# A change to a kernel

A Trainium2 kernel in Tile. Each change is traced through the code before it is run; then its result is given, and at the end why.

## The inputs

From the reference program:

~~~python
D_MODEL = 1024
BATCH = 1
SEQ = 256
DEPTH = 2
CHUNK = 64
Q_BLOCK = 128
EPS = 1e-6
MAX_OFFSET = 4096
HG_HEADS = 4
HG_DK = 128
HG_DV = 128
HG_WIDTH = HG_HEADS * HG_DV
MLA_HEADS = 8
MLA_NOPE = 64
MLA_ROPE = 32
MLA_V = 64
MLA_Q_LORA = 384
MLA_KV_LORA = 256
MLA_DQK = MLA_NOPE + MLA_ROPE
MLA_WIDTH = MLA_HEADS * MLA_V
ROPE_BASE = 10000.0
N_EXPERTS = 16
N_GROUPS = 4
EXPERTS_PER_GROUP = N_EXPERTS // N_GROUPS
TOPK_GROUPS = 1
TOP_K = 2
D_EXPERT = 512
IN_SIZES = (HG_HEADS * HG_DK,
            HG_HEADS * HG_DK,
            HG_HEADS * HG_DV,
            HG_WIDTH,
            MLA_Q_LORA,
            MLA_KV_LORA,
            MLA_ROPE,
            2 * D_MODEL)
IN_COLS = int(sum(IN_SIZES))
IN_SPLITS = tuple(int(v) for v in np.cumsum(IN_SIZES)[:-1])
kernel_name = "hybrid_hgrn2_mla_grouped_moe_adaln"
_drawn_inputs = setup_inputs
def setup_inputs(seed: int = 0) -> dict:
    key = jax.random.key(seed)
    ks = jax.random.split(key, 24)
    f32 = jnp.float32
    D = D_MODEL
    def nrm(k, shape, scale):
        return jax.random.normal(k, shape, f32) * scale
    positions = (jax.random.randint(ks[2], (BATCH, 1), 0, MAX_OFFSET, dtype=jnp.int32)
                 + jnp.arange(SEQ, dtype=jnp.int32)[None, :]).astype(jnp.int32)
    return {
        "x": nrm(ks[0], (BATCH, SEQ, D), 1.0),
        "c": nrm(ks[1], (BATCH, D), 1.0),
        "positions": positions,
        "ada_w": nrm(ks[3], (DEPTH, D, 6 * D), 0.5 * D ** -0.5),
        "ada_b": nrm(ks[4], (DEPTH, 6 * D), 0.02),
        "norm1_g": 1.0 + nrm(ks[5], (DEPTH, D), 0.02),
        "w_in": nrm(ks[6], (DEPTH, D, IN_COLS), D ** -0.5),
        "hg_lb_logits": nrm(ks[7], (DEPTH, HG_HEADS * HG_DK), 1.0),
        "hg_norm_g": 1.0 + nrm(ks[8], (DEPTH, HG_WIDTH), 0.02),
        "q_norm_g": 1.0 + nrm(ks[9], (DEPTH, MLA_Q_LORA), 0.02),
        "w_q_up": nrm(ks[10], (DEPTH, MLA_Q_LORA, MLA_HEADS * MLA_DQK), MLA_Q_LORA ** -0.5),
        "kv_norm_g": 1.0 + nrm(ks[11], (DEPTH, MLA_KV_LORA), 0.02),
        "w_kv_up": nrm(ks[12], (DEPTH, MLA_KV_LORA, MLA_HEADS * (MLA_NOPE + MLA_V)), MLA_KV_LORA ** -0.5),
        "w_br_a": nrm(ks[13], (DEPTH, HG_WIDTH, D), HG_WIDTH ** -0.5),
        "w_br_b": nrm(ks[14], (DEPTH, MLA_WIDTH, D), MLA_WIDTH ** -0.5),
        "w_out": nrm(ks[15], (DEPTH, D, D), D ** -0.5),
        "norm2_g": 1.0 + nrm(ks[16], (DEPTH, D), 0.02),
        "w_router": nrm(ks[17], (D, N_EXPERTS), D ** -0.5),
        "router_bias": nrm(ks[18], (N_EXPERTS,), 0.01),
        "w_gate": nrm(ks[19], (DEPTH, N_EXPERTS, D, D_EXPERT), D ** -0.5),
        "w_up": nrm(ks[20], (DEPTH, N_EXPERTS, D, D_EXPERT), D ** -0.5),
        "w_down": nrm(ks[21], (DEPTH, N_EXPERTS, D_EXPERT, D), D_EXPERT ** -0.5),
        "final_g": 1.0 + nrm(ks[22], (D,), 0.02),
    }
def setup_inputs(seed=0):
    import zlib
    import numpy as np
    out = dict(_drawn_inputs(seed))
    spreads = {}
    factors = {'norm1_g': 4.41,
     'hg_lb_logits': 3.821,
     'hg_norm_g': 3.752,
     'q_norm_g': 4.211,
     'kv_norm_g': 6.71,
     'final_g': 8.104,
     'norm2_g': 2.849}
    for name, (base, spread) in spreads.items():
        noise = np.random.default_rng([zlib.crc32(name.encode()), seed]).standard_normal(out[name].shape)
        drawn = base * np.exp(spread * noise) if base else spread * noise
        out[name] = __import__('jax').numpy.asarray(drawn.astype(out[name].dtype))
    for name, factor in factors.items():
        out[name] = (out[name] * factor).astype(out[name].dtype)
    return out
~~~

## The kernel

This version passes the check below. Parts that the changes do not touch are left out, as marked.

~~~python
from contextlib import ExitStack
import numpy as np
import concourse.bass as bass
import concourse.tile as tile
from concourse import mybir
from concourse._compat import with_exitstack
F32 = mybir.dt.float32
F32R = mybir.dt.float32r
U8 = mybir.dt.uint8
BF16 = mybir.dt.bfloat16
I32 = mybir.dt.int32
AF = mybir.ActivationFunctionType
ALU = mybir.AluOpType
AX = mybir.AxisListType
ENG = mybir.EngineType
P = 128
T = 256
NT = T // P
D = 1024
J = D // P
DEPTH = 2
EPS = 1e-6
HEADS = 4
LEVELS = (1, 2, 4, 8, 16, 32, 64)
MH = 8
NOPE = 64
ROPE = 32
DQK = NOPE + ROPE
MV = 64
QL = 384
KVL = 256
E = 16
NG = 4
CAP = 64
F = 512
FJ = F // P
IN_COLS = 4768
C_Q, C_F, C_V, C_HG, C_CQ, C_KV, C_KR, C_G = 0, 512, 1024, 1536, 2048, 2432, 2688, 2720
N_LAT = QL + KVL + ROPE
NW = 4
SEC = 8192
HALF = SEC // 2
QUART = SEC // 4
QD = D // 4
BIG = 1e30
MAGIC = 12582912.0
INV2PI = 0.15915494309189535
PI2_A, PI2_B, PI2_C = 6.28125, 0.0019350051879882812, 3.019916e-07
PI_F = 3.1415925
_VEC = [("ident", P), ("iota", CAP), ("mb", 64), ("swap", P), ("inv", 1), ("sgn", 1), ("four", 1), ("lt4", 16),
# ... lines 51 to 53 left out
_AT = {}
for _n, _w in _VEC:
    _AT[_n] = (sum(w for m, w in _VEC[:len(_AT)]), _w)
N_VEC = sum(w for _, w in _VEC)
N_MSK = P * (len(LEVELS) + 2)
SECTIONS = ("qf", "vg", "ga", "gb", "br", "out")
def _constants():
# ... lines 61 to 63 left out
    c["iota"] = np.tile(1 + np.arange(CAP), (P, 1))
# ... lines 65 to 72 left out
    c["lt4"] = np.tile((k[None, :] < k[:, None]).reshape(1, 16), (P, 1))
# ... lines 74 to 79 left out
def _rows(w, lead=0):
    *a, r, n = w.shape
    k = r // P
    w = w.reshape(*a, k, P, n)
    return np.moveaxis(w, -2, -3)
def _lay_out(v):
    parts, msk = _constants()
    def cols(a):
        a = a.reshape(-1, P)
        return a.T
# ... lines 90 to 98 left out
    def pick(*spans):
        return np.concatenate([w_in[..., a:b] for a, b in spans], axis=-1)
# ... lines 101 to 117 left out
    xT = np.moveaxis(v["x"][0].reshape(T, J, P), 0, 2).transpose(1, 0, 2)
# ... lines 119 to 122 left out
def _ap(t, dims):
    return bass.AP(tensor=t.tensor, offset=t.offset, ap=[t.ap[0]] + [list(d) for d in dims])
@with_exitstack
def trunk(ctx: ExitStack, tc: tile.TileContext, x, pos, vec_in, msk_in, lat_in, wb, wq_in, wkv_in, ada_in, we,
          out, stop=None):
    nc = tc.nc
    pe, ve, ac, gp = nc.tensor, nc.vector, nc.scalar, nc.gpsimd
    one = ctx.enter_context(tc.tile_pool(name="one", bufs=1))
    wk = ctx.enter_context(tc.tile_pool(name="wk", bufs=1))
    ps = ctx.enter_context(tc.tile_pool(name="ps", bufs=8, space=bass.MemoryType.PSUM))
    uid = [0]
    def nm(s):
        uid[0] += 1
        return f"{s}_{uid[0]}"
    def bank():
        return ps.tile([P, 512], F32, tag="bank", name=nm("bank"))
    def t2(name, shape=None, dt=F32):
        return wk.tile(shape or [P, 2, T], dt, tag="t2", bufs=6, name=nm(name))
    def solo(tag, shape, dt=F32):
        return wk.tile(shape, dt, tag=tag, bufs=1, name=nm(tag))
    def mm(o, l, r, start, stop):
        pe.matmul(o, l, r, start=start, stop=stop)
    size = {t: HALF for t in ("A0", "A1", "B0", "B1", "C0", "C1", "x0", "x1")}
    size.update(r0=QUART, r1=QUART, vm=QUART // 2, attn=QUART // 2)
    free = set(size) - {"vm", "attn"}
    blocked = {"B1", "C0", "C1", "x0", "x1"}
    held = {}
    def fetch(key, tag, src, at=0, cuts=1):
        assert tag in free, (key, tag)
        free.discard(tag)
        n = src.shape[-1]
        t = wk.tile([P, size[tag]], F32, tag=tag, bufs=1, name=nm("_".join(map(str, key)) + tag))
        o = t if len(src.shape) == 2 else t.rearrange("p (q n) -> p q n", n=n)
        for c in range(cuts):
            c = slice(c * n // cuts, (c + 1) * n // cuts)
            nc.sync.dma_start(o[..., c], src[..., c])
        held.setdefault(key, []).append((at, t, tag))
    vec = one.tile([P, N_VEC], F32, name="vec")
    nc.sync.dma_start(vec, vec_in)
    def v_(name, i=0, n=None):
        o, w = _AT[name]
        return vec[:, o + i:o + (i + n if n else w)]
    xT = one.tile([P, J, T], F32, name="xT")
    for j in range(0, J, 4):
        ac.dma_start(xT[:, j:j + 4, :], x[:, j:j + 4, :])
    posi = solo("vm", [P, T], I32)
    ac.dma_start(posi, bass.AP(tensor=pos.tensor, offset=pos.offset, ap=[[0, P], [1, T]]))
    msk = one.tile([P, len(LEVELS) + 1, P], U8, name="msk")
    ident, swap = v_("ident"), v_("swap")
    first = [(1, wk.tile([P, HALF], F32, tag="C0", bufs=1, name="sc1a"), 0),
             (1, wk.tile([P, HALF], F32, tag="C1", bufs=1, name="sc1b"), 2),
             (0, wk.tile([P, HALF], F32, tag="x0", bufs=1, name="sh1a"), 0),
             (0, wk.tile([P, HALF], F32, tag="x1", bufs=1, name="sh1b"), 2)]
    for i, t, q in first:
        nc.sync.dma_start(t.rearrange("p (q n) -> p q n", q=2), ada_in[0, i, q:q + 2].rearrange("q p n -> p q n"))
    ada_at = {0: [(0, 2), (0, 3), (0, 4), (0, 5), (1, 0), (1, 1)], 1: [(1, 2), (1, 3), (1, 4), (1, 5)]}
    todo, atodo, layer = [], [], [-1]
    for l in range(DEPTH):
        todo.append([("sec", l, n, h) for n in ("lat",) + SECTIONS for h in range(2)])
        todo.append([("moe", l, p, i, h) for p in range(E // 2) for i in range(3) for h in range(2)
                     if (p, i, h) != (0, 0, 0)])
    def issue():
        while todo and not todo[0]:
            todo.pop(0)
        for n, part in enumerate(todo[:2]):
            while part:
                key = part[0]
                if key[0] == "sec":
                    tags = ("A0", "A1", "B0") if key[2] in ("lat", "qf") else ("A0", "A1")
                elif key[1] > layer[0] or n and todo[0] and (todo[0][0][0] == "moe" or todo[0][0][2] in ("lat", "qf")):
                    break
                else:
                    tags = ("B0", "B1", "C0", "C1", "x0", "x1") + (() if n and todo[0] else ("A0", "A1"))
                s = [t for t in tags if t in free and t not in blocked]
                if not s:
                    break
                part.pop(0)
                if key[0] == "sec":
                    _, l, name, h = key
                    fetch(key, s[0], lat_in[l, h] if name == "lat" else wb[l, SECTIONS.index(name), h])
                else:
                    _, l, p, i, h = key
                    fetch(key[:4], s[0], we[l, p, i][:, h * HALF:(h + 1) * HALF], h * HALF,
                          cuts=2 if p == E // 2 - 1 else 1)
            if part and part[0][0] == "moe":
                break
        while atodo:
            key = atodo[0]
            tags = ("r0", "r1") if len(atodo) % 2 else ("B1",)
            if not free.issuperset(tags):
                break
            for n, t in enumerate(tags):
# ... lines 215 to 217 left out
    def early(l):
        at = 0
        for t in ("vm", "attn", "r1"):
            free.add(t)
            fetch(("moe", l, 0, 0), t, we[l, 0, 0][:, at:at + size[t]], at)
            at += size[t]
    def take(*key):
        return held[key][0][1]
    def done(*key):
        free.update(tag for _, _, tag in held.pop(key))
        issue()
    def spent(l, p, i, upto):
        keep = []
        for at, t, tag in held["moe", l, p, i]:
            if at + t.shape[1] <= upto:
                free.add(tag)
            else:
                keep.append((at, t, tag))
        held["moe", l, p, i] = keep
        issue()
    def own(*tags):
        for t in tags:
            assert t in free, t
            blocked.add(t)
    def disown(*tags):
        blocked.difference_update(tags)
        issue()
    def section(l, name):
        def cols(k, c):
            w = take("sec", l, name, c // 512).rearrange("p (k n) -> p k n", k=J)
            return w[:, k:k + 4, c % 512:c % 512 + P]
        return cols
    def expert(l, p, i, j, q, c0):
        n = F if i < 2 else D
        o = (2 * j + q) * n + c0
        at, t, _ = max((x for x in held["moe", l, p, i] if x[0] <= o), key=lambda x: x[0])
        return t[:, o - at:o - at + 512]
    ones = one.tile([P, P], F32, name="ones")
    gp.memset(ones, 1.0)
    epsb = one.tile([P, 1], F32, name="epsb")
    gp.memset(epsb, EPS)
    onesb = one.tile([P, P], BF16, name="onesb")
    gp.memset(onesb, 1.0)
    ca = one.tile([P, J], F32, name="ca")
    ac.activation(ca, v_("c"), AF.Silu)
    mod = [one.tile([P, 6, J], F32, name=f"mod{l}") for l in range(DEPTH)]
    def ada_sum(l, s, q, w, part):
        b = bank()
        for j in range(J):
            g = 32 * (j % 4)
            pe.matmul(b[g:g + 32, :QD], ca[:, j:j + 1].to_broadcast([P, 32]), w[:, j * QD:(j + 1) * QD],
                      start=j < 4, stop=j >= 4, tile_position=(0, g))
        ac.copy(part, b[:, :QD])
        return l, s, q, part, v_("four")
    def ada_finish(l, s, q, part, col):
        b = bank()
        for j in range(2):
            mm(b[:, j:j + 1], part[:, j * P:(j + 1) * P], col, True, True)
        ve.tensor_add(mod[l][:, s, 2 * q:2 * q + 2], b[:, :2], v_("adab", (l * 6 + s) * J + 2 * q, 2))
    def ada_steps(sections, cycle):
        last = []
        for l, s, q in ((*a, q) for a in sections for q in (0, 2)):
            we, wo = (t[:, i * QUART:(i + 1) * QUART] for _, t, g in held["ada", l, s, q]
                      for i in range(t.shape[1] // QUART))
            acc = wk.tile([P, 2, QD], F32, tag="acc", bufs=2, name=nm("acc"))
            wj = we.rearrange("p (j n) -> p j n", j=J)
            gp.tensor_tensor(wj, wj, ca.unsqueeze(2).to_broadcast([P, J, QD]), ALU.mult)
            for k in (4, 2, 1):
                k *= QD
                gp.tensor_tensor(we[:, :k] if k > QD else acc[:, 0], we[:, :k], we[:, k:2 * k], ALU.add)
            yield
            for j in range(J):
                wj, cj, a = wo[:, j * QD:(j + 1) * QD], ca[:, j:j + 1], acc[:, 1]
                if j:
                    ve.scalar_tensor_tensor(a, wj, cj, a, op0=ALU.mult, op1=ALU.add)
                else:
                    ve.tensor_scalar(a, wj, cj, None, op0=ALU.mult)
                if j % 2:
                    yield
            for a in last:
                ada_finish(*a)
            last = [(l, s, q + i, acc[:, i], ones[:, 0:1]) for i in range(2)]
            for _ in range(cycle - 5):
                yield
            done("ada", l, s, q)
        for a in last:
            ada_finish(*a)
    def warm(col, func=AF.Sqrt):
        w = wk.tile([P, 1], F32, tag="warm", bufs=2, name=nm("warm"))
        ac.activation(w, col, func, bias=epsb, scale=0.0)
    def rstd_x(src):
        b = bank()
        s = t2("sq")
        ac.activation(s, src[:, 0:2, :], AF.Square)
        for q in range(1, 4):
            sq = t2("sq")
            ac.activation(sq, src[:, 2 * q:2 * q + 2, :], AF.Square)
            ve.tensor_add(s, s, sq)
        for j in range(2):
            mm(b[:, :T], ones, s[:, j, :], j == 0, j == 1)
        r = t2("rstd", [P, T])
        ac.activation(r, b[:, :T], AF.Sqrt, bias=epsb, scale=1.0 / D)
        ve.reciprocal(r, r)
        return r
    def split(hi, lo, src, eng=ve):
        ac.copy(hi, src)
        eng.tensor_tensor(lo, src, hi, ALU.subtract)
    def modulated(src, g, sc, sh, put):
        a = wk.tile([P, J], F32, tag="acol", bufs=2, name=nm("acol"))
        ve.scalar_tensor_tensor(a, sc, 1.0, g, op0=ALU.add, op1=ALU.mult)
        r = rstd_x(src)
        for j in range(0, J, 2):
            h = put(j)
            ve.tensor_mul(h, src[:, j:j + 2, :], r.unsqueeze(1).to_broadcast([P, 2, T]))
            for i in range(2):
                ac.activation(h[:, i, :], h[:, i, :], AF.Identity, bias=sh[:, j + i:j + i + 1],
                              scale=a[:, j + i:j + i + 1])
            put(j, h)
    for i, t, q in first:
        for c in range(t.shape[1] // QUART):
            part = wk.tile([P, QD], F32, tag="acc", bufs=2, name=nm("part"))
            ada_finish(*ada_sum(0, i, q + c, t[:, c * QUART:(c + 1) * QUART], part))
    lb = one.tile([P, 2, HEADS], F32, name="lb")
    oml = one.tile([P, 2, HEADS], F32, name="oml")
    tri = one.tile([P, P], BF16, name="tri")
    cosT = one.tile([P, T], F32, name="cosT")
    sinT = one.tile([P, T], F32, name="sinT")
    def setup():
        lbt = t2("lbt", [P, 4, HEADS])
        lbe, lbm, lbs = lbt[:, 0:2], lbt[:, 2], lbt[:, 3]
        lg = v_("lbl").rearrange("p (l h) -> p l h", l=2)
        ve.tensor_max(lbm, lg[:, 0], lg[:, 1])
        for l in range(2):
            ve.tensor_sub(lbe[:, l], lg[:, l], lbm)
        ac.activation(lbe, lbe, AF.Exp)
        ve.tensor_add(lbs, lbe[:, 0], lbe[:, 1])
        ve.reciprocal(lbs, lbs)
        for l in range(2):
            ve.tensor_mul(lbe[:, l], lbe[:, l], lbs)
        ve.tensor_sub(lb[:, 0], lbe[:, 0], lbe[:, 0])
        ve.tensor_add(lb[:, 1], lbe[:, 0], lbe[:, 1])
        ve.tensor_sub(lb[:, 1], lb[:, 1], lbe[:, 0])
        ve.tensor_scalar(oml, lb, -1.0, 1.0, op0=ALU.mult, op1=ALU.add)
        ang = t2("ang", [P, T])
        turns = t2("turns", [P, T])
        ve.tensor_copy(ang, posi)
        ve.tensor_scalar(ang, ang, v_("inv"), None, op0=ALU.mult)
        for o, off, add in ((cosT, 0.25, 1.5707963267948966), (sinT, 0.0, 0.0)):
            ve.tensor_scalar(turns, ang, INV2PI, off, op0=ALU.mult, op1=ALU.add)
            ve.tensor_scalar(turns, turns, MAGIC, None, op0=ALU.add)
            ve.tensor_scalar(turns, turns, MAGIC, None, op0=ALU.subtract)
            ve.scalar_tensor_tensor(o, turns, -PI2_A, ang, op0=ALU.mult, op1=ALU.add)
            ve.scalar_tensor_tensor(o, turns, -PI2_B, o, op0=ALU.mult, op1=ALU.add)
            ve.scalar_tensor_tensor(o, turns, -PI2_C, o, op0=ALU.mult, op1=ALU.add)
            if add:
                ve.tensor_scalar(o, o, add, None, op0=ALU.add)
            ve.tensor_scalar(o, o, PI_F, -PI_F, op0=ALU.min, op1=ALU.max)
            ac.activation(o, o, AF.Sin)
        ve.tensor_scalar(sinT, sinT, v_("sgn"), None, op0=ALU.mult)
        trif, mskf = t2("trif", [P, P]), solo("vm", [P, len(LEVELS) + 1, P])
        nc.sync.dma_start(trif, msk_in[:, N_MSK - P:])
        nc.sync.dma_start(mskf, msk_in[:, :N_MSK - P].rearrange("p (n t) -> p n t", t=P))
        gp.tensor_copy(tri, trif)
        gp.tensor_copy(msk, mskf)
    def mixer(l, after):
        own("B1", "C0", "C1", "x0", "x1")
        layer[0] = l
        atodo.extend(("ada", *a, q) for a in ada_at[l] for q in (0, 2))
        issue()
        wq, wqr = solo("o9", [P, 3, MH * NOPE]), solo("attn", [P, 3, MH * ROPE])
        n = 3 * MH * NOPE
        nc.sync.dma_start(wq, wq_in[l, :, :n].rearrange("p (k n) -> p k n", k=3))
        nc.sync.dma_start(wqr, wq_in[l, :, n:].rearrange("p (k n) -> p k n", k=3))
        HG, GQ = (wk.tile([P, HALF], F32, tag=t, bufs=1, name=nm(t)) for t in ("C0", "C1"))
        fT, qs, hg, vh = (HG[:, i * 1024:(i + 1) * 1024].rearrange("p (h t) -> p h t", h=HEADS) for i in range(4))
        vhv = HG[:, 3072:4096].rearrange("p (t n) -> p t n", t=NT)
        ga = GQ[:, 0:2048].rearrange("p (j t) -> p j t", j=J)
        wkv = GQ[:, 0:2048].rearrange("p (k n) -> p k n", k=2)
        QK = GQ[:, 2048:4096].rearrange("p (a h t) -> p a h t", a=2, h=HEADS)
        nc.sync.dma_start(wkv, wkv_in[l].rearrange("p (k n) -> p k n", k=2))
        sh1, sc1, g1 = (mod[l][:, s, :] for s in (0, 1, 2))
        hh = solo("hA", [P, J, T], F32R)
        hl = solo("hB", [P, J, T], F32R)
        def put_h(j, h=None):
            if h is None:
                return t2("h")
            split(hh[:, j:j + 2, :], hl[:, j:j + 2, :], h)
        modulated(xT, v_("n1g", l * J, J), sc1, sh1, put_h)
        aside = [ada_steps(ada_at[l], 7 if l == 0 else 11)]
        def tick():
            for g in list(aside):
                if next(g, aside) is aside:
                    aside.remove(g)
        W = solo("x1", [P, NW, 2, 4, P], F32R)
        unit = [0]
        def wunit(src):
            u = unit[0] % NW
            unit[0] += 1
            v = [W[:, u, i] for i in range(2)]
            if src.shape[1] < 4:
                v = [a.rearrange("p k n -> p (k n)").rearrange("p (k n) -> p k n", k=2) for a in v]
            if len(src.shape) == 4:
                split(*(a.rearrange("p k (d n) -> p k d n", d=4) for a in v), src)
            else:
                split(*v, src)
            tick()
            return v
        def product(w, x, k0, o, first, last):
            wh, wl = w
            for k in range(4):
                for q, (a, b) in enumerate(((wh, x[0]), (wh, x[1]), (wl, x[0]))):
                    pe.matmul(o, a[:, k, :], b[:, k0 + k, :], start=first and k == 0 and q == 0,
                              stop=last and k == 3 and q == 2)
        def dense(w, c0, x, o, ks=(0, 4), kx=0):
            for n, k in enumerate(ks):
                product(wunit(w(k, c0)), x, k - kx, o, n == 0, n == len(ks) - 1)
        def pair(w, c0, x, **kw):
            b = bank()
            for i in range(2):
                dense(w, c0 + i * P, x, b[:, i * T:(i + 1) * T], **kw)
            return b
        def gemm(lhs, rhs, n, o):
            for k in range(n):
                mm(o, lhs(k), rhs(k), k == 0, k == n - 1)
        hx = (hh, hl)
        k0 = QL + KVL
        cq = HG[:, 3072:3840].rearrange("p (b t) -> p b t", b=3)
# ... lines 445 to 447 left out
        for k in (0, 4):
            w = take("sec", l, "lat", k // 4)[:, :4 * N_LAT].rearrange("p (k n) -> p k n", k=4)
            for i in range(6):
                if i < 5:
                    src = w[:, :, i * P:(i + 1) * P]
                else:
                    src = w[:, :, k0:k0 + ROPE].unsqueeze(2).to_broadcast([P, 4, 4, ROPE])
                product(wunit(src), hx, k, bs[i][:, :T], k == 0, k == 4)
            done("sec", l, "lat", k // 4)
        if l == 0:
            setup()
        for i in range(5):
            ac.copy(lat[i], bs[i][:, :T])
        kr = t2("kr")
        ac.copy(kr[:, 0, :], bs[5][:, :T])
        b = bank()
        mm(b[:, :T], swap, kr[:, 0, :], True, True)
        rows = slice(64, 96)
        ve.tensor_mul(kr[rows, 1, :], kr[rows, 0, :], cosT[rows])
        ve.tensor_mul(kr[rows, 0, :], b[rows, :T], sinT[rows])
        ve.tensor_add(kr[rows, 0, :], kr[rows, 0, :], kr[rows, 1, :])
        qkT = solo("x0", [P, 2, MH, T])
        qT, kT = qkT[:, 0], qkT[:, 1]
        ac.copy(kT[rows], kr[rows, 0, :].unsqueeze(1).to_broadcast([32, MH, T]))
        w = section(l, "qf")
        for i in range(2):
            b = pair(w, 256 * i, hx)
            ac.activation(fT[:, 2 * i:2 * i + 2, :], b, AF.Sigmoid)
        done("sec", l, "qf", 0)
        for h in range(HEADS):
            ve.tensor_scalar(fT[:, h, :], fT[:, h, :], oml[:, l, h:h + 1], lb[:, l, h:h + 1],
                             op0=ALU.mult, op1=ALU.add)
        b = bank()
        for i in range(5):
            if i in (0, 2, 3):
                sq = t2("lsq")
                n = 1 if i == 2 else 2
                ac.activation(sq[:, :n, :], ckv if i == 3 else cq[:, i:i + n, :], AF.Square)
            mm(b[:, :T] if i < 3 else b[:, T:], ones, sq[:, i % 2 if i < 3 else i - 3, :],
               i in (0, 3), i in (2, 4))
        r = t2("lr")
        ac.activation(r[:, 0, :], b[:, :T], AF.Sqrt, bias=epsb, scale=1.0 / QL)
        ac.activation(r[:, 1, :], b[:, T:], AF.Sqrt, bias=epsb, scale=1.0 / KVL)
        ve.reciprocal(r, r)
        for i in range(5):
            gcol = v_("qng", 3 * l + i, 1) if i < 3 else v_("kvng", 2 * l + i - 3, 1)
            ve.scalar_tensor_tensor(lat[i], lat[i], gcol, r[:, i // 3, :],
                                    op0=ALU.mult, op1=ALU.mult)
# ... lines 496 to 515 left out
        def up(wt, xs, dst):
            for i in range(2):
                b = bank()
                for h in range(2):
                    n = 2 * i + h
                    gemm(lambda k: wt[:, k, n * P:(n + 1) * P], lambda k: xs[k], len(xs), b[:, h * T:(h + 1) * T])
                for q in range(2):
                    ac.copy(dst[0:64, 4 * i + q:4 * i + q + 3:2, :],
                            b[64 * q:64 * q + 64, :].rearrange("p (h t) -> p h t", h=2))
# ... lines 525 to 531 left out
        attn = solo("attn", [P, NT, HEADS, P])
# ... lines 533 to 536 left out
        def level_products(n):
            src = [QK[:, 0], QK[:, 1]] if n >= 0 else [qs, QK[:, 1]]
            for t in range(NT):
                b = bank()
                for h in range(HEADS):
                    mm(b[:, h * P:(h + 1) * P], src[1][:, h, t * P:(t + 1) * P],
                       src[0][:, h, t * P:(t + 1) * P], True, True)
                ve.copy_predicated(attn[:, t], msk[:, n + 1, :].unsqueeze(1).to_broadcast([P, HEADS, P]),
                                   b.rearrange("p (h t) -> p h t", h=HEADS))
        def level_update(n):
            m = LEVELS[n]
            nb = HEADS * T // (2 * m)
            v = _ap(QK[:, 0], [[HEADS * T - m, 2], [2 * m, nb], [1, m]])
            v = bass.AP(tensor=v.tensor, offset=v.offset + m, ap=v.ap)
            f = _ap(tot[n], [[1, 2], [2, nb], [0, m]])
            ve.tensor_mul(v, v, f)
            if n < 6:
                ve.tensor_mul(tot[n + 1], tot[n][:, 0::2], tot[n][:, 1::2])
        ob = solo("o9", [P, 2, 4, T], F32R)
        scale = DQK ** -0.5
        def scores(t, hs):
# ... lines 558 to 564 left out
            mx = wk.tile([P, 4], F32, tag="mx", bufs=2, name=nm("mx"))
            sm = wk.tile([P, 4], F32, tag="sm", bufs=2, name=nm("sm"))
# ... lines 567 to 574 left out
            return p
        def attend(t, hs, p):
            nk = t + 1
            b = bank()
# ... lines 579 to 597 left out
        def gate(w, g, i):
            b = pair(w, 256 * i, hx)
            ac.activation(g[:, 2 * i:2 * i + 2, :], b, AF.Tanh, scale=0.5)
# ... lines 601 to 668 left out
        for sq in sqs:
# ... lines 670 to 717 left out
        hg1 = wk.tile([P, J], F32, tag="hg1", bufs=1, name=nm("hg1"))
        ve.tensor_scalar(hg1, g1, 0.5, None, op0=ALU.mult)
# ... lines 720 to 733 left out
    def moe(l):
        sh2, sc2, g2 = (mod[l][:, s, :] for s in (3, 4, 5))
        acol = wk.tile([P, J], F32, tag="acol", bufs=2, name=nm("acol"))
        ve.scalar_tensor_tensor(acol, sc2, 1.0, v_("n2g", l * J, J), op0=ALU.add, op1=ALU.mult)
        small = wk.tile([P, 512], F32, tag="acc", bufs=2, name=nm("small"))
        used = [0]
        def sm(shape, name, dt=F32):
            if dt != F32:
                return wk.tile(shape, dt, tag=name, bufs=1, name=nm(name))
            n = int(np.prod(shape[1:]))
            v = small[:, used[0]:used[0] + n]
            used[0] += n
            return v.rearrange("p (a b) -> p a b", b=shape[2]) if len(shape) == 3 else v
# ... lines 747 to 775 left out
        ac.activation(rt, rt, AF.Sqrt, bias=epsb, scale=1.0 / D)
        warm(rt[:, 0:1], AF.Sigmoid)
        ve.reciprocal(rt, rt)
        TE = [P, NT, E]
        TG = [P, NT, NG]
        sc = sm(TE, "sc")
# ... lines 782 to 784 left out
        hth, htl = solo("hB", [P, NT, J, P], F32R), solo("r0", [P, NT, J, P], F32R)
# ... lines 786 to 795 left out
        def ahead(v, n, o):
            sh = [P, n, 4, 4]
            vi, vj = v.unsqueeze(3).to_broadcast(sh), v.unsqueeze(2).to_broadcast(sh)
            gt, eq = (cmp[:, i, :16 * n].rearrange("p (n i j) -> p n i j", n=n, i=4) for i in range(2))
            ve.tensor_tensor(eq, vj, vi, ALU.is_equal)
            ve.tensor_tensor(gt, vj, vi, ALU.is_gt)
            ve.tensor_tensor(eq, eq, lt4.unsqueeze(1).to_broadcast(sh), ALU.mult)
            ve.tensor_add(gt, gt, eq)
            ve.tensor_reduce(o, gt, axis=AX.X, op=ALU.add)
# ... lines 805 to 808 left out
        ve.scalar_tensor_tensor(top, e4, 2.0, b4, op0=ALU.is_lt, op1=ALU.mult)
# ... lines 810 to 821 left out
        cw, left, den = sm(TE, "cw"), sm(TE, "left"), sm([P, NT], "den")
        rank = rk[:, :NT * E].rearrange("p (t e) -> p t e", t=NT)
        rq = sm(TE, "rq")
        ve.scalar_tensor_tensor(rq, rank, 1.0, selb, op0=ALU.add, op1=ALU.mult)
# ... lines 826 to 834 left out
        ve.tensor_reduce(den, cw, axis=AX.X, op=ALU.add)
        ve.reciprocal(den, den)
        ve.tensor_mul(cw, cw, den.unsqueeze(2).to_broadcast(TE))
        ve.scalar_tensor_tensor(left, rank, float(CAP), cw, op0=ALU.is_ge, op1=ALU.mult)
        cmax = sm([P, 1], "cmax")
        ve.tensor_reduce(cmax, rk[:, 2 * E:3 * E], axis=AX.X, op=ALU.max)
        cmaxi = sm([P, 1], "cmaxi", I32)
        ve.tensor_copy(cmaxi, cmax)
        sr = wk.tile([P, 512], F32R, tag="acc", bufs=2, name=nm("sr"))
# ... lines 844 to 851 left out
        def build_scatter(i):
            for t in range(NT):
                b = bank()
                for q in range(4):
                    mm(b[:, q * P:(q + 1) * P], oh[t][:, 4 * i + q, :], identr, True, True)
                ac.copy(St[i][:, :, t * P:(t + 1) * P], b.rearrange("p (q t) -> p q t", q=4))
        def weights(p):
            b = bank()
            for n in range(4):
                mm(b[:, :2], oh[n // 2][:, p, :], cws[:, n % 2, n // 2, 2 * p:2 * p + 2], n == 0, n == 3)
            for q in range(2):
                h = slice(64 * q, 64 * q + 64)
                ve.tensor_copy(wcol[h, p:p + 1], b[h, q:q + 1])
        def gather(p):
            for i in range(4):
                b = bank()
                for q in range(2):
                    j = 2 * i + q
                    bq = b[:, q * T:(q + 1) * T]
                    for n, x in enumerate((hth, hth, htl, htl)):
                        mm(bq, x[:, n % 2, j, :], oh[n % 2][:, p:p + 2, :].rearrange("p a s -> p (a s)"),
                           n == 0, n == 3)
                    o = xe[:, j].rearrange("p a s -> p (a s)")
                    if q:
                        ac.activation(o, bq, AF.Identity, bias=sh2[:, j:j + 1], scale=acol[:, j:j + 1])
                    else:
                        ve.tensor_scalar(o, bq, acol[:, j:j + 1], sh2[:, j:j + 1], op0=ALU.mult, op1=ALU.add)
        def pair_mm(x, i, p, halves=1):
            bs = [bank() for _ in range(halves)]
            k = FJ if i == 2 else J
            for j in range(k):
                for half, b in enumerate(bs):
                    for q in range(2):
                        pe.matmul(b[64 * q:64 * q + 64, :], x(j, q), expert(l, p, i, j, q, half * 512),
                                  start=(j == 0), stop=(j == k - 1), tile_position=(0, 64 * q))
                spent(l, p, i, (j + 1) * SEC // k)
            return bs
        def scatter(p):
            for i in range(4):
                b = bank()
                for q in range(2):
                    j = 2 * i + q
                    for n in range(2):
                        mm(b[:, q * T:(q + 1) * T], yv[:, n, j * P:(j + 1) * P], St[p // 4][:, p % 4, :],
                           n == 0, n == 1)
                for q in range(2):
                    j = 2 * i + q
                    ve.scalar_tensor_tensor(xT[:, j, :], b[:, q * T:(q + 1) * T], g2[:, j:j + 1],
                                            xT[:, j, :], op0=ALU.mult, op1=ALU.add)
        gather(0)
        for p in range(E // 2):
            xs = lambda j, q: xe[:, j, p % 2, 64 * q:64 * q + 64]
            bg, = pair_mm(xs, 0, p)
            he = t2("he", [P, FJ, P])
            sg = t2("sg", [P, FJ, P])
            ac.activation(sg, bg.rearrange("s (j f) -> s j f", j=FJ), AF.Silu)
# ... lines 908 to 915 left out
            for j in range(FJ):
                pe.transpose(b[:, j * P:(j + 1) * P], he[:, j, :], ident)
            heT = t2("heT", [P, FJ, P])
            ac.copy(heT, b.rearrange("p (j s) -> p j s", j=FJ))
            if p:
                scatter(p - 1)
            wc = wcol[:, p:p + 1]
            for half, b in enumerate(pair_mm(lambda j, q: heT[:, j, 64 * q:64 * q + 64], 2, p, 2)):
                c = slice(half * 512, (half + 1) * 512)
                ac.activation(yv[:, 0, c], b, AF.Copy, scale=wc)
                ve.scalar_tensor_tensor(yv[:, 1, c], b, wc, yv[:, 0, c], op0=ALU.mult, op1=ALU.subtract)
        scatter(E // 2 - 1)
        over = nc.values_load(cmaxi[0:1, 0:1], engines=[ENG.SP, ENG.Activation, ENG.DVE, ENG.PE, ENG.Pool],
                              min_val=0, max_val=T)
        with tc.If(over > CAP):
            hT, htok = solo("hA", [P, J, T]), solo("r1", [P, NT, J, P])
            ve.tensor_add(htok, hth, htl)
            for t in range(NT):
                for i in range(2):
                    b = bank()
                    for q in range(4):
                        pe.transpose(b[:, q * P:(q + 1) * P], htok[:, t, 4 * i + q, :], ident)
                    for q in range(4):
                        j = 4 * i + q
                        ve.tensor_scalar(hT[:, j, t * P:(t + 1) * P], b[:, q * P:(q + 1) * P], acol[:, j:j + 1],
                                         sh2[:, j:j + 1], op0=ALU.mult, op1=ALU.add)
            with tc.For_i(0, E // 2, 1) as p:
                for q in range(2):
                    spill(l, p, q, hT, left[:, :, q::2], g2)
        warm(cmax)
    def spill(l, p, q, hT, lefts, g2):
        lcol = t2("lcol", [P, NT, 1])
        ve.tensor_copy(lcol, lefts[:, :, bass.ds(p, 1)])
        ldiag = t2("ldiag", [P, NT, P])
        for t in range(NT):
            ve.tensor_scalar(ldiag[:, t, :], ident, lcol[:, t, :], None, op0=ALU.mult)
        b = bank()
        for t in range(NT):
            mm(b[:, t * P:(t + 1) * P], ones, ldiag[:, t, :], True, True)
        lrow = t2("lrow", [P, T])
        ve.tensor_copy(lrow, b[:, :T])
        for fb in range(FJ):
            gu = solo("o9", [P, 2, J, P])
            for i in range(2):
                nc.sync.dma_start(gu[:, i], we[l, bass.ds(p, 1), i].rearrange(
                    "o p (j q f) -> p (o j) q f", j=J, q=2)[:, :, q, fb * P:(fb + 1) * P])
            wd = solo("vm", [P, D])
            c0 = (2 * fb + q) * D
            nc.sync.dma_start(wd, we[l, bass.ds(p, 1), 2, :, c0:c0 + D].rearrange("o p d -> p (o d)"))
            b = bank()
            for i in range(2):
                for j in range(J):
                    mm(b[:, i * T:(i + 1) * T], gu[:, i, j, :], hT[:, j, :], j == 0, j == J - 1)
            hh = t2("hh", [P, T])
            ac.activation(hh, b[:, :T], AF.Silu)
            ve.tensor_mul(hh, hh, b[:, T:])
            ve.tensor_mul(hh, hh, lrow)
            for j in range(0, J, 2):
                b = bank()
                for i in range(2):
                    mm(b[:, i * T:(i + 1) * T], wd[:, (j + i) * P:(j + i + 1) * P], hh, True, True)
                for i in range(2):
                    ve.scalar_tensor_tensor(xT[:, j + i, :], b[:, i * T:(i + 1) * T], g2[:, j + i:j + i + 1],
                                            xT[:, j + i, :], op0=ALU.mult, op1=ALU.add)
    def final():
        o = solo("hA", [P, J, T])
        r = rstd_x(xT)
        for j in range(0, J, 2):
            for i in (j, j + 1):
                ve.scalar_tensor_tensor(o[:, i, :], xT[:, i, :], v_("fg", i, 1), r, op0=ALU.mult, op1=ALU.mult)
            if j % 4 == 2:
                nc.sync.dma_start(out[:, j - 2:j + 2, :], o[:, j - 2:j + 2, :])
    if stop == "pre":
        nc.sync.dma_start(out, xT)
        return
    for l in range(DEPTH):
        m = moe(l)
        mixer(l, m)
        if stop == f"mix{l}":
            nc.sync.dma_start(out, xT)
            return
        for _ in m:
            pass
        if stop == f"moe{l}":
            nc.sync.dma_start(out, xT)
            return
    final()
def kernel(**inputs):
    import concourse.bacc as bacc
    from concourse.bass_utils import run_bass_kernel_spmd
    nc = bacc.Bacc("TRN2", target_bir_lowering=False, num_devices=1)
    arrays, args = {}, []
    for name, a in _lay_out(inputs).items():
        arrays[f"in_{name}"] = a
        args.append(nc.dram_tensor(f"in_{name}", a.shape, mybir.dt.from_np(a.dtype), kind="ExternalInput").ap())
    out = nc.dram_tensor("out_x", (P, J, T), F32, kind="ExternalOutput").ap()
    with tile.TileContext(nc) as tc:
        trunk(tc, *args, out)
    r = run_bass_kernel_spmd(nc, [arrays], core_ids=[0])
    y = np.asarray(r.results[0]["out_x"])
    return np.ascontiguousarray(y.transpose(2, 1, 0).reshape(1, T, D))
~~~

## The check

Each version is built for the chip and then run in the instruction-level simulator with its race detector on. The run must end, and the outputs must be finite and agree with the reference within bounds. A version can fail by a data race, a semaphore race, a deadlock, NaN or inf, wrong values, a read of memory that it has not written, or a refusal by the build. The simulator fills memory that was never written with NaN and refuses most reads of bytes that still belong to an earlier tile. Tile gives a tile its slot at its first write; tiles of one tag take their slots in the order in which the code first writes them, while other ready work may be reordered; a deadlock over slots is found when the kernel is built.

## Change 1, to the kernel above

~~~diff
--- before.py
+++ after.py
@@ -163,10 +163,9 @@
         o, w = _AT[name]
         return vec[:, o + i:o + (i + n if n else w)]
     xT = one.tile([P, J, T], F32, name="xT")
-    for j in range(0, J, 4):
-        ac.dma_start(xT[:, j:j + 4, :], x[:, j:j + 4, :])
+    nc.sync.dma_start(xT, x)
     posi = solo("vm", [P, T], I32)
-    ac.dma_start(posi, bass.AP(tensor=pos.tensor, offset=pos.offset, ap=[[0, P], [1, T]]))
+    nc.sync.dma_start(posi, bass.AP(tensor=pos.tensor, offset=pos.offset, ap=[[0, P], [1, T]]))
     msk = one.tile([P, len(LEVELS) + 1, P], U8, name="msk")
     ident, swap = v_("ident"), v_("swap")
     first = [(1, wk.tile([P, HALF], F32, tag="C0", bufs=1, name="sc1a"), 0),
@@ -174,7 +173,10 @@
              (0, wk.tile([P, HALF], F32, tag="x0", bufs=1, name="sh1a"), 0),
              (0, wk.tile([P, HALF], F32, tag="x1", bufs=1, name="sh1b"), 2)]
     for i, t, q in first:
-        nc.sync.dma_start(t.rearrange("p (q n) -> p q n", q=2), ada_in[0, i, q:q + 2].rearrange("q p n -> p q n"))
+        cuts = 2 if (i, q) == (0, 2) else 1
+        for c in range(cuts):
+            o, n = t.rearrange("p (q n) -> p q n", q=2), 2 // cuts
+            nc.sync.dma_start(o[:, c:c + n], ada_in[0, i, q + c:q + c + n].rearrange("q p n -> p q n"))
     ada_at = {0: [(0, 2), (0, 3), (0, 4), (0, 5), (1, 0), (1, 1)], 1: [(1, 2), (1, 3), (1, 4), (1, 5)]}
     todo, atodo, layer = [], [], [-1]
     for l in range(DEPTH):
@@ -305,59 +307,32 @@
     def warm(col, func=AF.Sqrt):
         w = wk.tile([P, 1], F32, tag="warm", bufs=2, name=nm("warm"))
         ac.activation(w, col, func, bias=epsb, scale=0.0)
-    def rstd_x(src):
-        b = bank()
-        s = t2("sq")
-        ac.activation(s, src[:, 0:2, :], AF.Square)
-        for q in range(1, 4):
-            sq = t2("sq")
-            ac.activation(sq, src[:, 2 * q:2 * q + 2, :], AF.Square)
-            ve.tensor_add(s, s, sq)
-        for j in range(2):
-            mm(b[:, :T], ones, s[:, j, :], j == 0, j == 1)
+    def square_sum(b, q):
+        sq = t2("sq")
+        ac.activation(sq, xT[:, 2 * q:2 * q + 2, :], AF.Square)
+        for i in range(2):
+            mm(b[:, :T], ones, sq[:, i, :], q + i == 0, q + i == 4)
+    def rstd(b):
         r = t2("rstd", [P, T])
         ac.activation(r, b[:, :T], AF.Sqrt, bias=epsb, scale=1.0 / D)
         ve.reciprocal(r, r)
         return r
+    def normed(b):
+        r = rstd(b)
+        hs = []
+        for j in range(0, J, 2):
+            hs.append(t2("h"))
+            ve.tensor_mul(hs[-1], xT[:, j:j + 2, :], r.unsqueeze(1).to_broadcast([P, 2, T]))
+        return hs
     def split(hi, lo, src, eng=ve):
         ac.copy(hi, src)
         eng.tensor_tensor(lo, src, hi, ALU.subtract)
-    def modulated(src, g, sc, sh, put):
-        a = wk.tile([P, J], F32, tag="acol", bufs=2, name=nm("acol"))
-        ve.scalar_tensor_tensor(a, sc, 1.0, g, op0=ALU.add, op1=ALU.mult)
-        r = rstd_x(src)
-        for j in range(0, J, 2):
-            h = put(j)
-            ve.tensor_mul(h, src[:, j:j + 2, :], r.unsqueeze(1).to_broadcast([P, 2, T]))
-            for i in range(2):
-                ac.activation(h[:, i, :], h[:, i, :], AF.Identity, bias=sh[:, j + i:j + i + 1],
-                              scale=a[:, j + i:j + i + 1])
-            put(j, h)
-    for i, t, q in first:
-        for c in range(t.shape[1] // QUART):
-            part = wk.tile([P, QD], F32, tag="acc", bufs=2, name=nm("part"))
-            ada_finish(*ada_sum(0, i, q + c, t[:, c * QUART:(c + 1) * QUART], part))
     lb = one.tile([P, 2, HEADS], F32, name="lb")
     oml = one.tile([P, 2, HEADS], F32, name="oml")
     tri = one.tile([P, P], BF16, name="tri")
     cosT = one.tile([P, T], F32, name="cosT")
     sinT = one.tile([P, T], F32, name="sinT")
-    def setup():
-        lbt = t2("lbt", [P, 4, HEADS])
-        lbe, lbm, lbs = lbt[:, 0:2], lbt[:, 2], lbt[:, 3]
-        lg = v_("lbl").rearrange("p (l h) -> p l h", l=2)
-        ve.tensor_max(lbm, lg[:, 0], lg[:, 1])
-        for l in range(2):
-            ve.tensor_sub(lbe[:, l], lg[:, l], lbm)
-        ac.activation(lbe, lbe, AF.Exp)
-        ve.tensor_add(lbs, lbe[:, 0], lbe[:, 1])
-        ve.reciprocal(lbs, lbs)
-        for l in range(2):
-            ve.tensor_mul(lbe[:, l], lbe[:, l], lbs)
-        ve.tensor_sub(lb[:, 0], lbe[:, 0], lbe[:, 0])
-        ve.tensor_add(lb[:, 1], lbe[:, 0], lbe[:, 1])
-        ve.tensor_sub(lb[:, 1], lb[:, 1], lbe[:, 0])
-        ve.tensor_scalar(oml, lb, -1.0, 1.0, op0=ALU.mult, op1=ALU.add)
+    def tables():
         ang = t2("ang", [P, T])
         turns = t2("turns", [P, T])
         ve.tensor_copy(ang, posi)
@@ -374,12 +349,42 @@
             ve.tensor_scalar(o, o, PI_F, -PI_F, op0=ALU.min, op1=ALU.max)
             ac.activation(o, o, AF.Sin)
         ve.tensor_scalar(sinT, sinT, v_("sgn"), None, op0=ALU.mult)
+        lbt = t2("lbt", [P, 4, HEADS])
+        lbe, lbm, lbs = lbt[:, 0:2], lbt[:, 2], lbt[:, 3]
+        lg = v_("lbl").rearrange("p (l h) -> p l h", l=2)
+        ve.tensor_max(lbm, lg[:, 0], lg[:, 1])
+        for l in range(2):
+            ve.tensor_sub(lbe[:, l], lg[:, l], lbm)
+        ac.activation(lbe, lbe, AF.Exp)
+        ve.tensor_add(lbs, lbe[:, 0], lbe[:, 1])
+        ve.reciprocal(lbs, lbs)
+        for l in range(2):
+            ve.tensor_mul(lbe[:, l], lbe[:, l], lbs)
+        ve.tensor_sub(lb[:, 0], lbe[:, 0], lbe[:, 0])
+        ve.tensor_add(lb[:, 1], lbe[:, 0], lbe[:, 1])
+        ve.tensor_sub(lb[:, 1], lb[:, 1], lbe[:, 0])
+        ve.tensor_scalar(oml, lb, -1.0, 1.0, op0=ALU.mult, op1=ALU.add)
+    def masks():
         trif, mskf = t2("trif", [P, P]), solo("vm", [P, len(LEVELS) + 1, P])
         nc.sync.dma_start(trif, msk_in[:, N_MSK - P:])
         nc.sync.dma_start(mskf, msk_in[:, :N_MSK - P].rearrange("p (n t) -> p n t", t=P))
         gp.tensor_copy(tri, trif)
         gp.tensor_copy(msk, mskf)
-    def mixer(l, after):
+    tables()
+    b = bank()
+    for q in range(4):
+        square_sum(b, q)
+    hs0 = normed(b)
+    last = None
+    for i, t, q in first:
+        for c in range(2):
+            part = wk.tile([P, QD], F32, tag="acc", bufs=2, name=nm("part"))
+            part = ada_sum(0, i, q + c, t[:, c * QUART:(c + 1) * QUART], part)
+            if last:
+                ada_finish(*last)
+            last = part
+    ada_finish(*last)
+    def mixer(l, hs, after):
         own("B1", "C0", "C1", "x0", "x1")
         layer[0] = l
         atodo.extend(("ada", *a, q) for a in ada_at[l] for q in (0, 2))
@@ -398,11 +403,14 @@
         sh1, sc1, g1 = (mod[l][:, s, :] for s in (0, 1, 2))
         hh = solo("hA", [P, J, T], F32R)
         hl = solo("hB", [P, J, T], F32R)
-        def put_h(j, h=None):
-            if h is None:
-                return t2("h")
-            split(hh[:, j:j + 2, :], hl[:, j:j + 2, :], h)
-        modulated(xT, v_("n1g", l * J, J), sc1, sh1, put_h)
+        a = wk.tile([P, J], F32, tag="acol", bufs=2, name=nm("acol"))
+        ve.scalar_tensor_tensor(a, sc1, 1.0, v_("n1g", l * J, J), op0=ALU.add, op1=ALU.mult)
+        for j, h in zip(range(0, J, 2), hs):
+            for i in range(2):
+                k = j + i
+                ac.activation(hh[:, k, :], h[:, i, :], AF.Identity, bias=sh1[:, k:k + 1], scale=a[:, k:k + 1])
+                ve.tensor_scalar(h[:, i, :], h[:, i, :], a[:, k:k + 1], sh1[:, k:k + 1], op0=ALU.mult, op1=ALU.add)
+            ve.tensor_tensor(hl[:, j:j + 2, :], h, hh[:, j:j + 2, :], ALU.subtract)
         aside = [ada_steps(ada_at[l], 7 if l == 0 else 11)]
         def tick():
             for g in list(aside):
@@ -455,7 +463,7 @@
                 product(wunit(src), hx, k, bs[i][:, :T], k == 0, k == 4)
             done("sec", l, "lat", k // 4)
         if l == 0:
-            setup()
+            masks()
         for i in range(5):
             ac.copy(lat[i], bs[i][:, :T])
         kr = t2("kr")
@@ -886,7 +894,7 @@
                                   start=(j == 0), stop=(j == k - 1), tile_position=(0, 64 * q))
                 spent(l, p, i, (j + 1) * SEC // k)
             return bs
-        def scatter(p):
+        def scatter(p, total=None):
             for i in range(4):
                 b = bank()
                 for q in range(2):
@@ -898,6 +906,29 @@
                     j = 2 * i + q
                     ve.scalar_tensor_tensor(xT[:, j, :], b[:, q * T:(q + 1) * T], g2[:, j:j + 1],
                                             xT[:, j, :], op0=ALU.mult, op1=ALU.add)
+                if total is not None:
+                    square_sum(total, i)
+        def overflow():
+            over = nc.values_load(cmaxi[0:1, 0:1], engines=[ENG.SP, ENG.Activation, ENG.DVE, ENG.PE, ENG.Pool],
+                                  min_val=0, max_val=T)
+            room = [t for t in ("C0", "C1", "x0", "x1", "B1") if t in free][:2]
+            with tc.If(over > CAP):
+                both = solo(room[0], [P, 2, J * T])
+                hT = both[:, 0].rearrange("p (j t) -> p j t", j=J)
+                htok = both[:, 1].rearrange("p (t j d) -> p t j d", t=NT, j=J)
+                ve.tensor_add(htok, hth, htl)
+                for t in range(NT):
+                    for i in range(2):
+                        b = bank()
+                        for q in range(4):
+                            pe.transpose(b[:, q * P:(q + 1) * P], htok[:, t, 4 * i + q, :], ident)
+                        for q in range(4):
+                            j = 4 * i + q
+                            ve.tensor_scalar(hT[:, j, t * P:(t + 1) * P], b[:, q * P:(q + 1) * P],
+                                             acol[:, j:j + 1], sh2[:, j:j + 1], op0=ALU.mult, op1=ALU.add)
+                with tc.For_i(0, E // 2, 1) as p:
+                    for q in range(2):
+                        spill(l, p, q, hT, left[:, :, q::2], g2, room[1])
         gather(0)
         for p in range(E // 2):
             xs = lambda j, q: xe[:, j, p % 2, 64 * q:64 * q + 64]
@@ -919,54 +950,40 @@
             ac.copy(heT, b.rearrange("p (j s) -> p j s", j=FJ))
             if p:
                 scatter(p - 1)
+            if p == E // 2 - 1:
+                overflow()
+                warm(xT[:, 0, 0:1])
             wc = wcol[:, p:p + 1]
             for half, b in enumerate(pair_mm(lambda j, q: heT[:, j, 64 * q:64 * q + 64], 2, p, 2)):
                 c = slice(half * 512, (half + 1) * 512)
                 ac.activation(yv[:, 0, c], b, AF.Copy, scale=wc)
                 ve.scalar_tensor_tensor(yv[:, 1, c], b, wc, yv[:, 0, c], op0=ALU.mult, op1=ALU.subtract)
-        scatter(E // 2 - 1)
-        over = nc.values_load(cmaxi[0:1, 0:1], engines=[ENG.SP, ENG.Activation, ENG.DVE, ENG.PE, ENG.Pool],
-                              min_val=0, max_val=T)
-        with tc.If(over > CAP):
-            hT, htok = solo("hA", [P, J, T]), solo("r1", [P, NT, J, P])
-            ve.tensor_add(htok, hth, htl)
-            for t in range(NT):
-                for i in range(2):
-                    b = bank()
-                    for q in range(4):
-                        pe.transpose(b[:, q * P:(q + 1) * P], htok[:, t, 4 * i + q, :], ident)
-                    for q in range(4):
-                        j = 4 * i + q
-                        ve.tensor_scalar(hT[:, j, t * P:(t + 1) * P], b[:, q * P:(q + 1) * P], acol[:, j:j + 1],
-                                         sh2[:, j:j + 1], op0=ALU.mult, op1=ALU.add)
-            with tc.For_i(0, E // 2, 1) as p:
-                for q in range(2):
-                    spill(l, p, q, hT, left[:, :, q::2], g2)
-        warm(cmax)
-    def spill(l, p, q, hT, lefts, g2):
-        lcol = t2("lcol", [P, NT, 1])
+        sums.append(bank())
+        scatter(E // 2 - 1, sums[-1])
+    def spill(l, p, q, hT, lefts, g2, room):
+        w = solo(room, [P, HALF])
+        gu = w[:, :2 * J * P].rearrange("p (i j f) -> p i j f", i=2, j=J)
+        wd = w[:, 2048:3072]
+        ldiag = w[:, 3072:3328].rearrange("p (t d) -> p t d", t=NT)
+        lrow, hh = w[:, 3328:3584], w[:, 3584:3840]
+        lcol = w[:, 3840:3840 + NT].unsqueeze(2)
         ve.tensor_copy(lcol, lefts[:, :, bass.ds(p, 1)])
-        ldiag = t2("ldiag", [P, NT, P])
         for t in range(NT):
             ve.tensor_scalar(ldiag[:, t, :], ident, lcol[:, t, :], None, op0=ALU.mult)
         b = bank()
         for t in range(NT):
             mm(b[:, t * P:(t + 1) * P], ones, ldiag[:, t, :], True, True)
-        lrow = t2("lrow", [P, T])
         ve.tensor_copy(lrow, b[:, :T])
         for fb in range(FJ):
-            gu = solo("o9", [P, 2, J, P])
             for i in range(2):
                 nc.sync.dma_start(gu[:, i], we[l, bass.ds(p, 1), i].rearrange(
                     "o p (j q f) -> p (o j) q f", j=J, q=2)[:, :, q, fb * P:(fb + 1) * P])
-            wd = solo("vm", [P, D])
             c0 = (2 * fb + q) * D
             nc.sync.dma_start(wd, we[l, bass.ds(p, 1), 2, :, c0:c0 + D].rearrange("o p d -> p (o d)"))
             b = bank()
             for i in range(2):
                 for j in range(J):
                     mm(b[:, i * T:(i + 1) * T], gu[:, i, j, :], hT[:, j, :], j == 0, j == J - 1)
-            hh = t2("hh", [P, T])
             ac.activation(hh, b[:, :T], AF.Silu)
             ve.tensor_mul(hh, hh, b[:, T:])
             ve.tensor_mul(hh, hh, lrow)
@@ -979,18 +996,19 @@
                                             xT[:, j + i, :], op0=ALU.mult, op1=ALU.add)
     def final():
         o = solo("hA", [P, J, T])
-        r = rstd_x(xT)
+        r = rstd(sums[-1])
         for j in range(0, J, 2):
             for i in (j, j + 1):
                 ve.scalar_tensor_tensor(o[:, i, :], xT[:, i, :], v_("fg", i, 1), r, op0=ALU.mult, op1=ALU.mult)
             if j % 4 == 2:
                 nc.sync.dma_start(out[:, j - 2:j + 2, :], o[:, j - 2:j + 2, :])
+    sums = []
     if stop == "pre":
         nc.sync.dma_start(out, xT)
         return
     for l in range(DEPTH):
         m = moe(l)
-        mixer(l, m)
+        mixer(l, normed(sums[-1]) if l else hs0, m)
         if stop == f"mix{l}":
             nc.sync.dma_start(out, xT)
             return
~~~

### Trace

1. Hunks in order.
- `xT` and `posi` loads move to the sync queue; `xT` becomes one DMA.
- The `first` load with (i, q) = (0, 2) is cut into two DMAs (tag x1).
- `rstd_x` and `modulated` give way to `square_sum`, `rstd`, `normed` (tags t2, bank). `setup` becomes `tables`.
- `tables`, the first square sum, `normed` and a pipelined `ada_sum`/`ada_finish` (tag acc) run before `mixer`; `masks` is split off.
- `mixer` writes `hh`, `hl` from `hs`.
- `setup()` becomes `masks()`.
- `scatter` gains `total`.
- `overflow()` uses tags from `room` and runs inside trip p = 7.
- `spill` packs its buffers into one HALF tile; `sums` holds a bank.
- `final` and layer 1 read `sums[-1]`.

2. Cut load: cuts = 2, n = 1. c = 0 writes `o[:, 0:1]` from `ada_in[0, 0, 2:3]`; c = 1 writes `o[:, 1:2]` from `[3:4]`. Both halves are covered. With cuts = 1, n = 2 gives `o[:, 0:2]`, the former transfer.

3. Flags of `square_sum`: `start = q + i == 0`, `stop = q + i == 4`. Pairs (0,0)→0, (0,1)→1, (1,0)→1, (2,1)→3, (3,0)→3, (3,1)→4. Start falls only on the first matmul and stop only on the last. Eight blocks add up to 1024 features, matching `scale=1.0 / D`. In `scatter` other groups start in between, each in its own `bank()` tile, so none clears the bits of `total`. `square_sum(total, i)` reads `xT[:, 2i:2i+2]` after the two updates of trip i.

4. t2 slots before `mixer` (bufs = 6). `tables` takes ang, turns, lbt; each is finished within `tables`. Four `sq` follow, released by their matmuls. `normed` holds r plus four h, five live. The h tiles are read at the head of `mixer`, which needs `mod[0][:, 0:2]`; `ada_sum` and `ada_finish` use acc and bank, no t2. No cycle forms. `range(2)` equals `HALF // QUART` = 4096 / 2048.

5. acc pipeline (bufs = 2): part 0 is written; part 1 is written, finish(0) frees slot 0; part 2 takes it, finish(1); the last is closed by `ada_finish(*last)`. Two are live at most. `part` is rebound to the tuple, which `ada_finish(*last)` unpacks into five arguments.

6. Tag vm (bufs = 1): `posi` is read by `ve.tensor_copy(ang, posi)` in `tables`, before `mskf` is written in `masks`. `lb`, `oml`, `cosT`, `sinT` are now written earlier than their readers.

7. `hh`/`hl`: the activation reads `h[:, i, :]` and writes F32R `hh`; VectorE then overwrites `h` in place with a·h + sh, a write after a read that Tile orders. `hl = h − hh` remains the residual of the VectorE value, so hh + hl reproduces it. Both pointer scalars are F32. All eight k are written. `m = moe(l)` is a generator, driven within and after `mixer`; for l = 1, `sums[-1]` was appended when `for _ in m` finished layer 0. The bank is read by `rstd` at once.

8. Question: what is `room` at p = 7? Gate and up weights of pair 7 are spent; the two down halves are still held. In layer 0, `issue` breaks on layer-1 moe keys (`key[1] > layer[0]`), and layer-1 lat/qf sections take only A0, A1, B0. So of C0, C1, x0, x1, B1 at most two are held by the down weights, leaving three. `atodo` may use B1, but its list was drained during `mixer`. Two tags are available. The tiles are [P, 2, 2048] and [P, 4096] F32, equal to HALF, so SBUF does not grow.

9. Question: can a later `fetch` take a room tag while it is in use? `free` is not updated. After `overflow`, `spent` calls `issue`; layer-0 keys left are layer-1 sections (A0, A1, B0), and any later tile under the tag waits for the release after the If. `own(...)` in the next `mixer` asserts the tags are in `free`, which holds because nothing discarded them.

10. Question: does the If block deadlock on slots? It schedules as a unit. It needs room[0], room[1] and banks. The previous tiles of those tags were read by `pair_mm` calls already traced. Live outside it, among others: `heT` (t2, read after), `hth`/`htl` (hB, r0), `acol`, `left`, the down weights. The old tags t2, o9, vm, hA, r1 are no longer requested inside, which removes the clash with yv, oh or xe still needed by `scatter(7)`. Banks live across the block: none, as `scatter(6)` has consumed its own and `sums.append(bank())` comes later. In the loop body `solo(room)` is taken twice, q = 0 then q = 1, the second after the first's last reader.

11. Layout of `w`: gu 0:2048, wd 2048:3072, ldiag 3072:3328, lrow 3328:3584, hh 3584:3840, lcol 3840:3842. Disjoint, below 4096. First write is `lcol`, then `ldiag`, `lrow`; for each fb, gu and wd are reloaded after the prior fb's matmuls read them, ordered by the tile's access history. Each region is written before its read. `htok` covers 2·8·128 = 2048 elements and `hT` is filled for t 0..1, j 0..7.

12. Question: are `hth`, `htl` intact at p = 7? They were read after the loop before; an earlier read sees the same data. `left` and `cmaxi` are written before `gather(0)`. The spill adds into `xT` before `scatter(7)`; the sum order changes by rounding only. `square_sum` comes after both, so the norm includes the spill.

13. `warm(xT[:, 0, 0:1])`: Sqrt of 0·x + EPS with finite written x, finite. A Silu inside the If before it only concerns the table load. Square follows in `scatter`.

14. Banks in the last scatter: `total` gets its slot at its first matmul, after bank i = 0; at most total plus four banks are live, of 8. `total` stays until `rstd`. The lines deciding t2 use in the router and `issue`'s tail are left out.

15. Layer 1: `normed` takes five t2 tiles after heT, he, sg are dead; hA's new `hh` waits for earlier hA users, all done in layer 0's moe. `final` takes hA and one t2.

16. Weighing: flags, coverage, slot counts and first writes all close. The riskiest new access is the If block placed inside trip 7 with tiles under `room`, closed by `room = [t for t in (...) if t in free][:2]`, which picks tags whose readers are already traced. Remaining risk lies in the builder's slot handling around the If and in unseen lines. The forecast is a pass.

Verdict before the run: it passes the check (chance of passing: 70 in 100).

### Result

The version passed the check.

## Why change 1 passed

A near version deadlocked:

~~~text
DeadlockException: Deadlock detected!
Tile ada_1_2_2r0_542_4420 (needed by I-4421, InstDMACopy from kernel.py::158) is waiting for a slot of tag 'r0' of pool 'wk' (bufs=1); all of that tag's slots are held by r0_280_2776.
Tile lcol_458_3954 (needed by I-3903, BassTileConditionalBlock from kernel.py::915) is waiting for a slot of tag 't2' of pool 'wk' (bufs=6); only 1 of that tag's slots is held (by heT_448_3859), but this control-flow block can't start until as many are free as its body uses.
Tile sec_1_lat_1A1_525_4346 (needed by I-4347, InstDMACopy from kernel.py::158) is waiting for a slot of tag 'A1' of pool 'wk' (bufs=1); all of that tag's slots are held by moe_0_7_2A1_430_3728.
[cut]
~~~

From that version to this one:

~~~diff
--- before.py
+++ after.py
@@ -962,7 +962,11 @@
         scatter(E // 2 - 1, sums[-1])
     def spill(l, p, q, hT, lefts, g2, room):
-        lcol = t2("lcol", [P, NT, 1])
+        w = solo(room, [P, HALF])
+        gu = w[:, :2 * J * P].rearrange("p (i j f) -> p i j f", i=2, j=J)
+        wd = w[:, 2048:3072]
+        ldiag = w[:, 3072:3328].rearrange("p (t d) -> p t d", t=NT)
+        lrow, hh = w[:, 3328:3584], w[:, 3584:3840]
+        lcol = w[:, 3840:3840 + NT].unsqueeze(2)
         ve.tensor_copy(lcol, lefts[:, :, bass.ds(p, 1)])
-        ldiag = t2("ldiag", [P, NT, P])
         for t in range(NT):
             ve.tensor_scalar(ldiag[:, t, :], ident, lcol[:, t, :], None, op0=ALU.mult)
@@ -970,13 +974,9 @@
         for t in range(NT):
             mm(b[:, t * P:(t + 1) * P], ones, ldiag[:, t, :], True, True)
-        lrow = t2("lrow", [P, T])
         ve.tensor_copy(lrow, b[:, :T])
         for fb in range(FJ):
-            w = solo(room, [P, HALF])
-            gu = w[:, :2 * J * P].rearrange("p (i j f) -> p i j f", i=2, j=J)
             for i in range(2):
                 nc.sync.dma_start(gu[:, i], we[l, bass.ds(p, 1), i].rearrange(
                     "o p (j q f) -> p (o j) q f", j=J, q=2)[:, :, q, fb * P:(fb + 1) * P])
-            wd = w[:, 2 * J * P:2 * J * P + D]
             c0 = (2 * fb + q) * D
             nc.sync.dma_start(wd, we[l, bass.ds(p, 1), 2, :, c0:c0 + D].rearrange("o p d -> p (o d)"))
@@ -985,5 +985,4 @@
                 for j in range(J):
                     mm(b[:, i * T:(i + 1) * T], gu[:, i, j, :], hT[:, j, :], j == 0, j == J - 1)
-            hh = t2("hh", [P, T])
             ac.activation(hh, b[:, :T], AF.Silu)
             ve.tensor_mul(hh, hh, b[:, T:])
~~~

The riskiest place is `overflow()`, now called between the write of `heT` and the `pair_mm` that reads it. The deciding rule comes from the message: where none of its body's tiles of a tag holds a slot yet, a control-flow block cannot start until as many slots of that tag are free as its body uses.

In the near version `spill` took `lcol`, `ldiag`, `lrow` and four `hh` from `t2`. That is 7 tiles a call and 14 over q = 0, 1, on a tag with `bufs=6`, and the message has the block waiting with only one slot held, so the body claims all six. `heT_448_3859` held one and is released only by the down-projection matmuls after the block, so `lcol_458_3954` waited for ever. The waits on r0 (likely `htl`, read inside the block) and on A1 (`moe_0_7_2A1_430_3728`, read after it) follow from that stall.

`w = solo(room, [P, HALF])` keeps it right: those four buffers become slices of `w`, and the body requests no `t2`. The kernel before the change had the same `t2` calls, protected by position: the `If` followed `scatter(E // 2 - 1)`, after `heT`'s last read.

The body also draws on `bank`, and `sums.append(bank())` comes after the block. No output shows whether `over > CAP` was taken; on the chip, not run.

The trace in hindsight. The forecast was right. Step 10 decided it: it listed `heT` as a live `t2` tile and saw that the body no longer requests `t2`, though it never stated the rule about free slots.

Step 10 is false in "oh or xe still needed by `scatter(7)`": `scatter` reads `yv`, `St`, `g2`, `xT` and its banks, neither `oh` nor `xe`. The clash the near run shows was with `heT`. Step 16 is incomplete where it calls the `If` block's risk closed by `room`: the near version's `spill` also took `room` and still deadlocked, and moving the `t2` buffers into `w` closed it.

Resting on left-out lines: step 7 (`moe` as a generator), step 8 (`atodo` drained) and step 10 (the tags of `yv`, `oh`, `xe`). The pass settles step 16's doubt about slot handling around the `If`; it does not show that steps 11 and 12's branch executed.

To carry over. When a `tc.If` block is moved earlier, list each pool tag its body allocates from and each tile of that tag written before the block and read after it. One such tile deadlocks the build if the body needs all of the tag's slots and the read after it cannot be scheduled ahead of the block.
